# A change to a kernel

A Trainium2 kernel in raw Bass. Each change is traced through the code before it is run; then its result is given, and at the end why.

## The inputs

From the reference program:

~~~python
D_MODEL = 1024
BATCH = 1
SEQ = 1024
DEPTH = 1
HEAD_DIM = 64
BLOCK_Q = 128
NORM_EPS = 1e-6
NEG_INF = -1e30
ATTN_SCALE = HEAD_DIM ** -0.5
SWA_HEADS = 4
SWA_KV_HEADS = 2
SWA_GROUP = SWA_HEADS // SWA_KV_HEADS
SWA_WINDOW = 128
FOX_HEADS = 4
SB_HEADS = 4
DSA_HEADS = 4
IDX_HEADS = 4
IDX_DIM = 64
IDX_SCALE = IDX_DIM ** -0.5
DSA_TOPK_MAX = 256
T5_BUCKETS = 32
T5_MAX_DISTANCE = 128
T5_HEADS = SWA_HEADS + DSA_HEADS
N_BRANCHES = 4
BRANCH_WIDTH = 4 * HEAD_DIM
N_GROUPS = 4
EXPERTS_PER_GROUP = 8
N_EXPERTS = N_GROUPS * EXPERTS_PER_GROUP
EXPERT_FF = 512
TOP_K_IN_GROUP = 2
MOE_BLOCK = 128
IN_COLS = sum(IN_SPLITS)
kernel_name = 'hybrid_gated_swa_fox_stickbreak_dsa_hmoe'
_drawn_inputs = setup_inputs
def setup_inputs(seed: int = 0) -> dict:
    key = jax.random.key(seed)
    ks = jax.random.split(key, 17)
    f32 = jnp.float32
    nrm = lambda k, shp: jax.random.normal(k, shp, f32)
    return {
        'x': nrm(ks[0], (BATCH, SEQ, D_MODEL)),
        'norm_mix_g': 1.0 + 0.02 * nrm(ks[1], (DEPTH, D_MODEL)),
        'w_in': nrm(ks[2], (DEPTH, D_MODEL, IN_COLS)) * D_MODEL ** -0.5,
        'forget_bias': jax.random.uniform(ks[3], (DEPTH, FOX_HEADS), f32, 1.0, 5.0),
        'attn_sinks': 0.5 * nrm(ks[4], (DEPTH, SWA_HEADS)),
        'qk_gain': 1.0 + 0.02 * nrm(ks[5], (DEPTH, 3, 2, HEAD_DIM)),
        'w_branch': nrm(ks[6], (DEPTH, N_BRANCHES, BRANCH_WIDTH, D_MODEL)) * BRANCH_WIDTH ** -0.5,
        'w_out': nrm(ks[7], (DEPTH, D_MODEL, D_MODEL)) * D_MODEL ** -0.5,
        't5_table': 0.5 * nrm(ks[8], (T5_BUCKETS, T5_HEADS)),
        'norm_ffn_g': 1.0 + 0.02 * nrm(ks[9], (DEPTH, D_MODEL)),
        'w_router_group': nrm(ks[10], (DEPTH, D_MODEL, N_GROUPS)) * D_MODEL ** -0.5,
        'b_router_group': 0.01 * nrm(ks[11], (DEPTH, N_GROUPS)),
        'w_router_expert': nrm(ks[12], (DEPTH, D_MODEL, N_EXPERTS)) * D_MODEL ** -0.5,
        'b_router_expert': 0.01 * nrm(ks[13], (DEPTH, N_EXPERTS)),
        'w_expert_up': nrm(ks[14], (DEPTH, N_EXPERTS, D_MODEL, 2 * EXPERT_FF)) * D_MODEL ** -0.5,
        'w_expert_down': nrm(ks[15], (DEPTH, N_EXPERTS, EXPERT_FF, D_MODEL)) * EXPERT_FF ** -0.5,
    }
def setup_inputs(seed=0):
    import zlib
    import numpy as np
    out = dict(_drawn_inputs(seed))
    spreads = {}
    factors = {'attn_sinks': 200.0, 'qk_gain': 4.021, 'b_router_group': 10.437, 'b_router_expert': 3.004}
    for name, (base, spread) in spreads.items():
        noise = np.random.default_rng([zlib.crc32(name.encode()), seed]).standard_normal(out[name].shape)
        drawn = base * np.exp(spread * noise) if base else spread * noise
        out[name] = jnp.asarray(drawn.astype(out[name].dtype))
    for name, factor in factors.items():
        out[name] = (out[name] * factor).astype(out[name].dtype)
    return out
~~~

## The kernel

This version passes the check below. Parts that the changes do not touch are left out, as marked.

~~~python
from contextlib import ExitStack, contextmanager
import numpy as np
import concourse.bass as bass
from concourse import mybir
ALU = mybir.AluOpType
ACT = mybir.ActivationFunctionType
AX = mybir.AxisListType.X
F32 = mybir.dt.float32
FR = mybir.dt.float32r
BF16 = mybir.dt.bfloat16
I32 = mybir.dt.int32
U32 = mybir.dt.uint32
P = 128
D = 1024
T = 1024
KC = D // P
NT = T // P
HALF = 512
HD = 64
NH = 4
# ... lines 21 to 32 left out
BAND = 2 * P
# ... lines 34 to 37 left out
GROUPS, PER_GROUP, EXPERTS, FF = 4, 8, 32, 512
MAX_BLOCKS = 48
SLOTS = (MAX_BLOCKS + 4) * P
PAIR, RING, RAW = 2, 4, 12
UP_PAIRS, DOWN_PAIRS = KC // PAIR, FF // P // PAIR
PAIRS = UP_PAIRS + DOWN_PAIRS
# ... lines 44 to 47 left out
    def sem(name):
        made.append(nc.alloc_semaphore(name))
        return made[-1]
# ... lines 51 to 60 left out
def align_right(nc, c, name, size):
    gap = (nc.sbuf_top - size - PHASE) % LINE
    if gap:
        c.enter_context(nc.sbuf_tensor(name, [P, gap // 4], F32, side="right"))
def multiply(pe, out, lhs, rhs, after_first=None):
    for k, ((a_hi, a_lo), (b_hi, b_lo)) in enumerate(zip(lhs, rhs)):
# ... lines 67 to 69 left out
        if k == 0 and after_first is not None:
# ... lines 71 to 76 left out
def build(nc, a, out):
# ... lines 78 to 85 left out
    h2d = dram("h2d", (T, D))
    slots = dram("slots", (SLOTS, 2), I32)
    with ExitStack() as top:
        ident = top.enter_context(nc.sbuf_tensor("ident", [P, P], F32))
        lg = top.enter_context(nc.sbuf_tensor("lg", [P, NT, 36], F32))
        sem = top.enter_context(semaphores(nc))
        ring = WeightRing(nc, sem, next_address(nc))
        landed = [[sem(f"{name}_stored{s}") for s in range(2)] for name in ("x2", "h2")]
        g_stored = [sem(f"gates_stored{s}") for s in range(2)]
        with ExitStack() as joint:
            with ExitStack() as mem:
# ... lines 97 to 110 left out
                mix(nc, a, joint_sem, block, logged, ident, lg, slots_qk, selm, sel_at, oh_at, oh, ol, qkh, qkl, vtok, crow,
                    gatesT, out, h2d, landed, ring, g_stored)
            ring.add_parts(nc, top)
            eblk = top.enter_context(nc.sbuf_tensor("eblk", [1, MAX_BLOCKS + 2], I32))
            pairs = top.enter_context(nc.sbuf_tensor("pairs", [1, 1], I32))
            route_and_experts(nc, a, joint_sem, block, logged, ident, lg, eblk, pairs, slots, h2d, out, ring, landed)
class GateStream:
    def __init__(self, nc, c, sem):
        sb = lambda n, s, d=F32: c.enter_context(nc.sbuf_tensor(n, s, d))
        self.raw = [sb(f"gs_raw{s}", [P, KC * P]) for s in range(3)]
# ... lines 121 to 125 left out
        self.w_loaded = [sem(f"gs_w_loaded{s}") for s in range(3)]
        self.stored = sem("gs_stored")
        self.w_high = sem("gs_w_high")
        self.w_low = sem("gs_w_low")
V_ROWS = 3
V_PIECES = 4 + -(-KC // V_ROWS)
GATE_PIECE = V_PIECES + QK_CHUNKS
# ... lines 133 to 136 left out
def project(nc, a, ident, hT, stream, selm, sel_at, qkh, qkl, vtok):
# ... lines 138 to 141 left out
    with ExitStack() as c:
        sb = lambda n, s, d=F32: c.enter_context(nc.sbuf_tensor(n, s, d))
        sem = c.enter_context(semaphores(nc))
        raw, wh, wl = stream.raw, stream.wh, stream.wl
        w_loaded, w_high, w_low = stream.w_loaded, stream.w_high, stream.w_low
        xt = [sb(f"pj_x{s}", [P, D]) for s in range(3)]
        g = sb("pj_g", [P, D])
# ... lines 149 to 157 left out
        over_vh = lambda name, n, cols, d=F32: nc.alloc_sbuf_tensor_at(name, [P, cols], d, offset=vh_at + n * HALF * 4)
# ... lines 159 to 220 left out
        def parts_of(p):
            if p >= V_PIECES:
                c = p - V_PIECES
                return flat(wh[c % 2][:, :, :]), flat(wl[c % 2][:, :, :]), raw[p % 3][:, :]
            if p < 4:
                return flat(vh[:, 2 * p:2 * p + 2, :]), flat(vl[:, 2 * p:2 * p + 2, :]), raw[p % 3][:, 0:2 * V0]
            j = (p - 4) * V_ROWS
            n = min(V_ROWS, KC - j)
            return vh1[:, j:j + n, :], vl1[:, j:j + n, :], raw[p % 3][:, 0:n * V1].rearrange("p (k n) -> p k n", k=n)
        @block.sync
        def _(sp):
# ... lines 232 to 235 left out
            def load(p):
                if p >= 3:
                    sp.wait_ge(w_low, p - 2)
                if p < 4:
                    src, n = a["w_v0"][p], 2 * V0
                elif p < V_PIECES:
                    j = (p - 4) * V_ROWS
                    n = min(V_ROWS, KC - j) * V1
                    src = a["w_v1"][:, j * V1:j * V1 + n]
                elif p < GATE_PIECE:
                    src, n = a["w_qk"][p - V_PIECES], KC * P
                else:
                    src, n = a["w_gate"][p - GATE_PIECE], KC * P
                sp.dma_start(raw[p % 3][:, 0:n], src).then_inc(w_loaded[p % 3], 16)
            def store_v(n):
                half, t = divmod(n, NT)
                sp.wait_ge(v_evacuated, v_evacuations(n))
                f, w = (n_ // HD * (HD + 1) for n_ in ((0, V_SIDE[0]) if half == 0 else V_SIDE))
# ... lines 254 to 259 left out
            sp.dma_start(g[:, :], a["norm_mix_g"].to_broadcast([P, D])).then_inc(g_loaded, 16)
# ... lines 261 to 281 left out
            for k in range(QK_CHUNKS):
# ... lines 283 to 285 left out
                if k == IDX_Q + 1:
                    sp.wait_ge(stored, 32 * (IDX_Q + 2))
                    sp.wait_ge(v_multiplied, 2 * NT)
                    for part, qk in enumerate((qkh, qkl)):
                        rows = slice(part * HD, (part + 1) * HD)
                        sp.dma_start(iq[rows, :, :].bitcast(F32), qk[IDX_Q * P:(IDX_Q + 2) * P, :].rearrange(
                            "(h d) t -> d h t", d=HD)).then_inc(idx_loaded, 16)
                        for half in range(2):
                            sp.dma_start(ik[half * HD:(half + 1) * HD, part, :].bitcast(F32),
# ... lines 295 to 298 left out
        def _(pool):
# ... lines 300 to 313 left out
            def low(p):
                pool.wait_ge(w_high, p + 1)
                hi, lo, src = parts_of(p)
                pool.tensor_tensor(lo, src, hi.bitcast(F32), ALU.subtract).then_inc(w_low, 1)
# ... lines 318 to 320 left out
        def _(act):
            act.preload_act_table_set("natural_log_exp_and_others")
            def root(t):
# ... lines 324 to 326 left out
                act.activation(ls[:, t:t + 1], ss[:, t:t + 1], ACT.Ln, scale=1.0 / D, bias=EPS).then_inc(x_act, 1)
# ... lines 328 to 332 left out
            def high(p):
                act.wait_ge(w_loaded[p % 3], 16 * (p // 3 + 1))
                if p >= V_PIECES + 2:
                    act.wait_ge(multiplied[1], p - V_PIECES - 1)
                hi, _, src = parts_of(p)
                act.activation(hi, src, ACT.Copy).then_inc(w_high, 1)
# ... lines 339 to 421 left out
        def _(dve):
# ... lines 423 to 445 left out
            def evacuate(k, h):
                cols = slice(h * HALF, (h + 1) * HALF)
# ... lines 448 to 450 left out
                if k == DSA_K:
                    dve.wait_ge(inverted, h + 1)
                    normal, plain = slice(0, HD), slice(HD, P)
# ... lines 454 to 519 left out
            assert rounds[0] == EARLY_ROUNDS, rounds
            dve.wait_ge(picked, 2 + 4 * EARLY_ROUNDS)
        @block.tensor
        def _(pe):
# ... lines 524 to 557 left out
            def half(k, h, between={}):
                pe.wait_ge(w_low, V_PIECES + k + 1)
# ... lines 560 to 563 left out
                cols = slice(h * HALF, (h + 1) * HALF)
# ... lines 565 to 573 left out
            def v_tile(n, halves, w, between={}):
                rows = slice(n % NT * P, (n % NT + 1) * P)
# ... lines 576 to 579 left out
                for q in range(KC):
                    if n == 0 and q % 2 == 0:
                        pe.wait_ge(w_low, q // 2 + 1)
                    pe.matmul(bank[:, 0:w], hT[0][:, q, rows], halves[0][:, q, :], start=(q == 0), stop=False)
                    pe.matmul(bank[:, 0:w], hT[0][:, q, rows], halves[1][:, q, :], start=False, stop=False)
                    last = pe.matmul(bank[:, 0:w], hT[1][:, q, rows], halves[0][:, q, :], start=False, stop=(q == KC - 1))
# ... lines 586 to 594 left out
            pe.wait_ge(w_low, V_PIECES)
            for n in range(NT, 2 * NT):
                v_tile(n, (vh1, vl1), V1)
            half(0, 0)
            half(0, 1, {3: turn_fg})
            half(1, 0, {6: lambda: means(0, 0)})
            half(1, 1, {1: lambda: means(0, 1)})
            for k in range(2, QK_CHUNKS):
# ... lines 603 to 610 left out
                for h in range(2):
                    half(k, h, hooks[h])
            pe.wait_ge(w_low, GATE_PIECE + 1)
            pe.wait_ge(rectified, len(UNITS))
            side = QK_CHUNKS % 2
            for h in range(2):
                cols = slice(h * HALF, (h + 1) * HALF)
                multiply(pe, si[:, cols], [(wh[side][:, q, :], wl[side][:, q, :]) for q in range(KC)],
                         [(hT[0][:, q, cols], hT[1][:, q, cols]) for q in range(KC)])
def select_and_gate(nc, a, hT, stream, slots, selm, sel_at, qkh, qkl, gatesT, crow, t5line, g_stored):
    with ExitStack() as c:
        sb = lambda n, s, d=F32: c.enter_context(nc.sbuf_tensor(n, s, d))
        sem = c.enter_context(semaphores(nc))
# ... lines 624 to 638 left out
        raw, wh, wl = stream.raw, stream.wh, stream.wl
        w_loaded, w_high, w_low = stream.w_loaded, stream.w_high, stream.w_low
# ... lines 641 to 663 left out
        place = lambda k: (GATE_PIECE + k) % 3
# ... lines 665 to 667 left out
        def _(sp):
            def load(k):
                sp.wait_ge(w_low, GATE_PIECE + k - 2)
                sp.dma_start(raw[place(k)][:, :], a["w_gate"][k]).then_inc(w_loaded[place(k)], 16)
# ... lines 672 to 694 left out
        def _(pool):
# ... lines 696 to 702 left out
            def low(k):
                pool.wait_ge(w_high, GATE_PIECE + k + 1)
                w2 = wh[side(k)][:, :, :].rearrange("p k n -> p (k n)")
                pool.tensor_tensor(wl[side(k)][:, :, :].rearrange("p k n -> p (k n)"), raw[place(k)][:, :],
                                   w2.bitcast(F32), ALU.subtract).then_inc(w_low, 1)
# ... lines 708 to 713 left out
            for v in range(2):
                for h in range(NH):
                    src = bass.AP(t5line.tensor, (v * NH + h) * T5_LINE, [[1, P], [1, BAND]])
                    pool.dma_start(reversed_[:, v * NH + h, :], src).then_inc(reversed_loaded, 16)
# ... lines 718 to 728 left out
            pool.wait_ge(w_low, GATE_PIECE + 9)
# ... lines 730 to 745 left out
        def _(act):
# ... lines 747 to 752 left out
            def high(k):
                act.wait_ge(w_loaded[place(k)], raw_count(k))
                act.wait_ge(gated, k * 2 - 2)
                act.activation(wh[side(k)][:, :, :], raw[place(k)][:, :].rearrange("p (k n) -> p k n", k=KC),
# ... lines 757 to 770 left out
        def _(dve):
# ... lines 772 to 793 left out
            for number, pair in enumerate(PICK_PAIRS):
                pick_rounds = TOPK // 8
                accs = [selm[:, sel_at[i]:sel_at[i] + i + 1, :].rearrange("p b k -> p (b k)") for i in pair]
                if number == 0:
                    pick_rounds -= EARLY_ROUNDS
                    dve.sem_inc(picked, 2)
# ... lines 800 to 804 left out
                with dve.Fori(0, pick_rounds) as rnd:
                    for j, acc in enumerate(accs):
                        dve.wait_ge(picked, rnd * 4 + n - 1 + j)
                        dve.sem_inc(wait_carrier, 1)
                        dve.max(top8[j][:, :], acc).then_inc(picked, 1)
                    for j, acc in enumerate(accs):
                        dve.wait_ge(picked, rnd * 4 + n + 1 + j)
                        dve.sem_inc(wait_carrier, 1)
# ... lines 813 to 818 left out
                if number == 1:
# ... lines 820 to 825 left out
                    for h in range(NH):
                        half = slice(h % 2 * BAND, (h % 2 + 1) * BAND)
                        dve.tensor_scalar(slots.t5[:, NH + h, :], tp[2 + h // 2][:, half], slots.far[:, h:h + 1], None,
# ... lines 829 to 834 left out
        def _(pe):
            pe.sem_inc(gated, 2)
            for k in range(NG):
                pe.wait_ge(w_low, GATE_PIECE + k + 1)
                for h in range(2):
# ... lines 840 to 843 left out
                    cols = slice(h * HALF, (h + 1) * HALF)
# ... lines 845 to 861 left out
        self.sem, self.n = sem, 0
# ... lines 863 to 913 left out
def load_head(sp, slots, H, qkh, qkl, crow):
# ... lines 915 to 919 left out
    for half in range(2):
        rows = slice(half * HD, (half + 1) * HD)
        sp.dma_start(slots.q[s][rows, :].bitcast(F32), q[half]).then_inc(slots.loaded[s], 16)
        sp.dma_start(slots.kh[s][rows, :].bitcast(F32), k[0]).then_inc(slots.loaded[s], 16)
        if kind != "fox":
            sp.dma_start(slots.kl[s][rows, :].bitcast(F32), k[1]).then_inc(slots.loaded[s], 16)
# ... lines 926 to 933 left out
def mix(nc, a, sem, block, logged, ident, lg, slots, selm, sel_at, oh_at, oh, ol, qkh, qkl, vtok, crow, gatesT, out, h2d, landed, ring, gates_stored):
# ... lines 935 to 938 left out
    def add_o_group(u, w):
        H, i = ATT_UNITS[w]
        order = TILES[HEADS[H][0]]
        if H % 2 == 1 and all(later // 4 != i // 4 for later in order[order.index(i) + 1:]):
# ... lines 943 to 959 left out
    with ExitStack() as c:
        sb = lambda n, s, d=F32: c.enter_context(nc.sbuf_tensor(n, s, d))
        slots.add(nc, c, (2, 3))
        over = lambda n, s, at, d=F32: nc.alloc_sbuf_tensor_at(n, s, d, offset=at)
# ... lines 964 to 1004 left out
        class Split:
            def __init__(self, name, high_at, low_at):
                self.raw = over(f"{name}_raw", [P, T], low_at)
# ... lines 1008 to 1017 left out
        in_oh = lambda name, n: over(name, [P, D], oh_at + n * ROW)
# ... lines 1019 to 1025 left out
        assert ring.raw_at[IN_ROUTE[1]] + 2 * ROW <= oh_at
        assert oh_at + 11 * ROW <= ring.raw_at[IN_ROUTE[2]] and ring.raw_at[IN_ROUTE[3]] + 2 * ROW <= oh_at + 2 * KC * ROW
# ... lines 1028 to 1092 left out
        def o_parts(g):
            pair, half, _ = groups[g][2]
            H = 2 * pair
            chunk = 2 * branch[HEADS[H][0]] + HEADS[H][1] // 2
            return [part_[:, chunk, half * HALF:(half + 1) * HALF] for part_ in (oh, ol, o_raw)]
        last_of = lambda kind: (KINDS.index(kind) + 1) * PER_KIND - 1
        @block.sync
        def _(sp):
            def load_v(kind):
                first, last = v_head(kind, 0) * (HD + 1), (v_head(kind, NH - 1) + 1) * (HD + 1)
                place, h = v_place[kind]
                at = h * (HD + 1)
                sp.dma_start(place[:, :, at:at + last - first], vtok[:, first:last].rearrange("(b p) d -> p b d", p=P)).then_inc(v_loaded[kind], 16)
            def load_wb(k):
                sp.dma_start(wb[k % 2].raw[:, :], a["w_br"][k]).then_inc(wb_loaded[k % 2], 16)
# ... lines 1108 to 1110 left out
            def load_wo(k):
                sp.dma_start(wo[k].raw[:, :], a["w_out"][:, k, :]).then_inc(wo_loaded[k], 16)
# ... lines 1113 to 1145 left out
                load_gate(n)
                if j == 1 and k + 1 <= 5:
                    load_wo(k + 1)
            sp.wait_ge(multiplied, NP - NB)
            load_wo(6)
            sp.wait_ge(multiplied, NP)
            load_wo(7)
            sp.dma_start(gcol[:, :], a["ffn_gain_cols"]).then_inc(small_loaded, 16)
            sp.dma_start(br[:, :], a["b_router"].to_broadcast([P, 36])).then_inc(small_loaded, 16)
            load_x(0)
            load_x(1)
            sp.dma_start(wr[:, :, :], a["w_router"]).then_inc(small_loaded, 16)
            sp.dma_start(g[:, :], a["norm_ffn_g"].to_broadcast([P, D])).then_inc(small_loaded, 16)
            for tile in range(NT):
                s = tile % 2
                sp.wait_ge(x2_made, tile + 1 + (tile == LAST))
                if tile + 2 < NT:
# ... lines 1163 to 1174 stand in the diff
                pool.memset(keep[s][:, T:T + 1], 1.0).then_inc(made, 1)
            pool.wait_ge(made, 2)
            for stored in gates_stored:
                pool.wait_ge(stored, 16 * NP // 2)
            slots.zero(pool, (2, 3))
            pool.wait_ge(slots.zeroed, 8)
            for n in o_group.values():
                after_group(pool, copied, n)
                hi, lo, raw = o_parts(n)
                pool.tensor_tensor(lo, raw, hi.bitcast(F32), ALU.subtract).then_inc(o_low, 1)
            for k in range(2, KC):
                pool.wait_ge(multiplied, NB * (k - 1))
                pool.dma_start(wb[k % 2].raw[:, :], a["w_br"][k]).then_inc(wb_late[k % 2], 16)
        @block.scalar
        def _(act):
            def soften(u):
# ... lines 1191 to 1214 left out
            def copy_turned(g, u):
# ... lines 1216 to 1218 left out
                if b is None:
                    hi, _, raw = o_parts(g)
                    act.activation(hi, flat(t_ps[g % 2]), ACT.Copy)
                    act.activation(raw, flat(t_ps[g % 2]), ACT.Copy).then_inc(done, 1)
# ... lines 1223 to 1226 left out
            def wb_hi(k):
# ... lines 1228 to 1231 left out
                act.activation(wb[k % 2].high[:, :], wb[k % 2].raw[:, :], ACT.Copy).then_inc(wb_high, 1)
            def wo_hi(k):
                act.wait_ge(wo_loaded[k], 16)
                act.activation(wo[k].high[:, :], wo[k].raw[:, :], ACT.Copy).then_inc(wo_high, 1)
# ... lines 1236 to 1276 left out
            for tile in range(LAST):
                square(tile, slice(0, D), ss[:, tile:tile + 1], tile + 1)
                act.wait_ge(squared, tile + 1)
                invert(tile, ss[:, tile:tile + 1], 1.0 / D, EPS)
                copy(tile, 0, KC, tile + 1)
            square(LAST, slice(0, HALF), ss[:, LAST:LAST + 1], NT)
            copy(LAST, 0, KC // 2, NT)
            square(LAST, slice(HALF, D), ss[:, NT:NT + 1], NT + 1)
            act.wait_ge(squared, NT + 1)
            act.wait_ge(half_mean, 1)
            invert(LAST, ss[:, NT:NT + 1], 1.0 / D, ss[:, LAST:LAST + 1])
            copy(LAST, KC // 2, KC, NT + 1)
        @block.vector
        def _(dve):
# ... lines 1291 to 1337 left out
            def finish(u):
# ... lines 1339 to 1342 left out
                place = o[:, i, H % 2 * HD:(H % 2 + 1) * HD]
# ... lines 1344 to 1350 left out
                dve.tensor_scalar(place, O[:, 0:HD], rden[u % 2][:, 0:1], None, ALU.mult).then_inc(done, 1)
            def low_part(pair):
                return dve.tensor_tensor(pair.low[:, :], pair.raw[:, :], pair.high[:, :].bitcast(F32), ALU.subtract)
# ... lines 1354 to 1432 left out
            for tile in range(LAST):
                if tile:
                    log(tile - 1)
                add_x(tile, slice(0, D), tile + 1)
# ... lines 1437 to 1440 left out
            add_x(LAST, slice(0, HALF), NT)
            dve.wait_ge(squared, NT)
            dve.tensor_scalar(ss[:, LAST:LAST + 1], ss[:, LAST:LAST + 1], 1.0 / D, EPS, ALU.mult, ALU.add).then_inc(half_mean, 1)
            add_x(LAST, slice(HALF, D), NT + 1)
# ... lines 1445 to 1447 left out
        def _(pe):
# ... lines 1449 to 1481 left out
            def turn_o(g):
                u, _, (pair, half, w) = groups[g]
                after(pe, finished, w)
                after_group(pe, copied, g - 2)
                for j in range(4):
                    last = pe.transpose(t_ps[g % 2][:, j, :], place_of(2 * pair)[:, half * 4 + j, :], ident[:, :])
# ... lines 1488 to 1512 left out
            def branch_product(n):
# ... lines 1514 to 1524 left out
                for h in range(2):
                    cols = slice(h * HALF, (h + 1) * HALF)
# ... lines 1527 to 1534 left out
            def partial(tile, k, h, first, final):
                s = tile % 2
                cols = slice(h * HALF, (h + 1) * HALF)
# ... lines 1538 to 1582 left out
            pe.wait_ge(x2_made, LAST - 1)
            for h in range(2):
                for k in range(KC):
                    last = partial(LAST, k, h, k == 0, k == KC - 1)
                    if k == KC - 1:
                        last.then_inc(projected, 1)
                    if h == 0 and k == 3:
                        turn_x2(LAST - 1, 0, KC, LAST)
                    if h == 1 and k == 1:
                        route(LAST - 1, 0, KC, LAST)
                    if h == 1 and k == 5:
                        turn_x2(LAST, 0, KC // 2, NT)
            turn_x2(LAST, KC // 2, KC, NT + 1)
            route(LAST, 0, KC // 2, NT)
            route(LAST, KC // 2, KC, NT + 1)
class WeightRing:
    ORDER = (2, 3, 0, 1, 6, 7, 8, 9, 4, 5, 10, 11)
# ... lines 1600 to 1608 stand in the diff
    def add_parts(self, nc, c):
        sb = lambda n, s, d=F32: c.enter_context(nc.sbuf_tensor(n, s, d))
        assert next_address(nc) == self.base
        sb("ex_raw_place", [P, (self.end - self.base) // 4])
        self.wh = [sb(f"ex_wh{r}", [P, PAIR, D], FR) for r in range(RING)]
# ... lines 1614 to 1623 stand in the diff
    dve.tensor_tensor(ring.wl[r][:, :, :], ring.raw[slot][:, :, :], ring.wh[r][:, :, :].bitcast(F32),
                      ALU.subtract).then_inc(ring.w_low, 1)
def route_and_experts(nc, a, sem, block, logged, ident, lg, eblk, pairs, slots, h2d, out, ring, landed):
    with ExitStack() as c:
        sb = lambda n, s, d=F32: c.enter_context(nc.sbuf_tensor(n, s, d))
        E8 = [P, NT, PER_GROUP]
        rank4 = sb("rt_rank4", [P, GROUPS])
        rank8 = sb("rt_rank8", [P, PER_GROUP])
        gs = sb("rt_gs", [P, NT, GROUPS])
        goh = sb("rt_goh", [P, NT, GROUPS])
        m0 = sb("rt_m0", [P, NT, 1])
        m1 = sb("rt_m1", [P, NT, 1])
        m2 = sb("rt_m2", [P, NT, 1])
        peak = sb("rt_peak", [P, NT, 1])
        gsum = sb("rt_gsum", [P, NT, 1])
        pg = sb("rt_pg", [P, NT, 1])
        ein = sb("rt_ein", E8)
# ... lines 1641 to 1645 left out
        full = sb("rt_full", [P, 2, NT, EXPERTS], BF16)
        ones = sb("rt_ones", [P, P], BF16)
        before = sb("rt_before", [P, P], BF16)
        steps = sb("rt_steps", [P, NT])
        count = sb("rt_count", [P, EXPERTS])
        nblk = sb("rt_nblk", [P, EXPERTS])
        bend = sb("rt_bend", [P, EXPERTS])
        base = sb("rt_base", [P, EXPERTS])
# ... lines 1654 to 1663 left out
        stride = sb("rt_stride", [P, EXPERTS])
        own = sb("rt_own", [P, 1])
        first = sb("rt_first", [P, EXPERTS])
        to_end = sb("rt_to_end", [P, EXPERTS])
        bcmp = sb("rt_bcmp", [P, EXPERTS])
        ebcol = sb("rt_ebcol", [P, 1])
        half = sb("rt_half", [1, 1])
# ... lines 1671 to 1674 left out
        wh, wl = ring.wh, ring.wl
        w_loaded, w_high, w_low, used = ring.w_loaded, ring.w_high, ring.w_low, ring.used
# ... lines 1677 to 1679 left out
        xg = [sb(f"ex_xg{s}", [P, D]) for s in range(2)]
        xa = [sb(f"ex_xa{s}", [P, D]) for s in range(2)]
# ... lines 1682 to 1691 left out
        yp = c.enter_context(nc.psum_tensor("ex_yp", [P, D], F32))
        ids_ps = c.enter_context(nc.psum_tensor("rt_ids", [P, FOUND, 2], F32))
        prod = xa[1][:, 0:2 * NT * EXPERTS].rearrange("p (k t e) -> p k t e", k=2, t=NT)
        by_group = xa[1][:, 512:768].rearrange("p (t q j) -> p t q j", t=NT, q=GROUPS)
        slot = xa[1][:, 768:1024].rearrange("p (t e) -> p t e", t=NT)
# ... lines 1697 to 1703 left out
        cmp = xa[1][:, 512:768].rearrange("p (e t) -> p e t", e=EXPERTS)
        ranks = yp[:, 0:NT * EXPERTS].rearrange("p (t e) -> p t e", t=NT)
        sums = yp[:, HALF:HALF + NT * EXPERTS].rearrange("p (t e) -> p t e", t=NT)
# ... lines 1707 to 1736 left out
        a_high = sem("ex_a_high")
        a_low = sem("ex_a_low")
        scaled = sem("ex_scaled")
        last_made = sem("ex_last_made")
        sv = slots.rearrange("(b p) a -> b p a", p=P)
        trips = lambda eng: eng.value_load(pairs[0:1, 0:1], min_val=EXPERTS // 2 - 1, max_val=MAX_BLOCKS // 2 - 1)
        position = lambda b, j: (b + 1) * PAIRS + j
        place = lambda s, j: ((s + 1) % 2 * PAIRS + j) % RAW
        SKIPPED = UP_PAIRS
        LAST_SLOT = place(1, PAIRS - 1)
        LAST_RING = LAST_SLOT % RING
        CONSTS = 16
        marks = {}
        @block.sync
        def _(sp):
            sp.wait_ge(logged, NT)
# ... lines 1753 to 1778 stand in the diff
            dve.sem_inc(scaled, 1)
            dve.sem_inc(ring.w_low, FIRST)
            done = [0]
            def step(ins):
                done[0] += 1
                ins.then_inc(d, 1)
                dve.wait_ge(d, done[0])
            bc = lambda ap, shape: ap.to_broadcast(shape)
            gate = [entry[:, k, :, 1:2].bitcast(F32) for k in range(2)]
            G4 = [P, NT, GROUPS]
            QJ = [P, NT, GROUPS, PER_GROUP]
            g = lg[:, :, 0:GROUPS]
            e = lg[:, :, GROUPS:GROUPS + EXPERTS].rearrange("p t (q j) -> p t q j", q=GROUPS)
            def first_max(oh, scores, top, rank, work, k):
                step(dve.tensor_tensor(work, scores, bc(top, [P, NT, k]), ALU.is_equal))
                step(dve.tensor_tensor(work, work, rank.unsqueeze(1).to_broadcast([P, NT, k]), ALU.mult))
# ... lines 1795 to 1819 left out
            S = [P, EXPERTS, NT]
# ... lines 1821 to 1828 left out
            E = [P, NT, EXPERTS]
            step(dve.scalar_tensor_tensor(slot, ranks, P - 0.5, base[:, :].unsqueeze(1).to_broadcast(E), ALU.is_ge, ALU.mult))
            step(dve.tensor_tensor(slot, slot, ranks, ALU.add))
            step(dve.tensor_tensor(slot, slot, first[:, :].unsqueeze(1).to_broadcast(E), ALU.add))
            step(dve.tensor_tensor(prod, full[:, :, :, :], slot.unsqueeze(1).to_broadcast([P, 2, NT, EXPERTS]), ALU.mult))
# ... lines 1834 to 1856 left out
            step(dve.tensor_tensor(halfc[:, :], bend[0:1, EXPERTS - 1:EXPERTS].to_broadcast([1, MAX_BLOCKS // 2]),
                                   evens[:, :], ALU.is_gt))
            step(dve.tensor_reduce(half[:, :], halfc[:, :], AX, ALU.add))
            step(dve.tensor_scalar(pairs[:, :], half[:, :], -1.0, None, ALU.add))
# ... lines 1861 to 1881 left out
            def low_in_route(p):
                dve.wait_ge(ring.w_high, p + 1)
                split_low(dve, ring, p, p % RING)
            def low(b, s, j, skipped=0):
                dve.wait_ge(w_high, position(b, j) + 1 - skipped)
                split_low(dve, ring, place(s, j), place(s, j) % RING)
# ... lines 1888 to 1897 left out
            low_in_route(IN_ROUTE[0])
            x_lo(0, 0)
            for p in IN_ROUTE[1:]:
# ... lines 1901 to 1905 left out
            gate_up(0, position(0, 0))
# ... lines 1907 to 1911 left out
            with dve.Fori(0, n) as it:
                for s in range(2):
# ... lines 1914 to 1920 left out
                    gate_up(b + 1, position(b, UP_PAIRS))
# ... lines 1922 to 1927 left out
            gate_up(n * 2 + 1, position(n * 2, UP_PAIRS))
            low(n * 2 + 1, 1, UP_PAIRS, SKIPPED)
            a_lo(n * 2 + 1, xh[0], xl[0])
            for i in range(PAIR):
                dve.wait_ge(w_high, position(n * 2 + 1, UP_PAIRS + 1) + 1 + i - SKIPPED)
                dve.tensor_tensor(wl[LAST_RING][:, i, :], ring.raw[LAST_SLOT][:, i, :],
                                  wh[LAST_RING][:, i, :].bitcast(F32), ALU.subtract).then_inc(w_low, 1)
        @block.gpsimd
        def _(pool):
# ... lines 1937 to 1947 left out
            pool.wait_ge(zeroed, 5)
            const(pool.affine_select(out=before[:, :], in_=before[:, :], compare_op=ALU.is_gt, fill=0.0, base=0,
                                     pattern=[[1, P]], channel_multiplier=-1))
            const(pool.memset(ones[:, :], 1.0))
            const(pool.memset(steps[:, 0:1], 4.0 * T))
            const(pool.affine_select(out=own[:, :], in_=own[:, :], compare_op=ALU.is_ge, fill=0.0, base=EXPERTS - 1,
                                     pattern=[[0, 1]], channel_multiplier=-1))
            const(pool.iota(first[:, :], pattern=[[P, EXPERTS]], base=0, channel_multiplier=0, **F))
            const(pool.iota(to_end[:, :], pattern=[[-P, EXPERTS]], base=(EXPERTS - 1) * P, channel_multiplier=0, **F))
            const(pool.memset(stride[:, EXPERTS - 1:EXPERTS], 0.0))
            const(pool.iota(number[:, :, 0], pattern=[[0, NT]], base=-P, channel_multiplier=1, **F))
            const(pool.iota(number[:, :, 1], pattern=[[P, NT]], base=P - T, channel_multiplier=0, **F))
            const(pool.iota(spot[:, :], pattern=[[1, P]], base=0, channel_multiplier=0, **F))
            const(pool.iota(bcol[:, :], pattern=[[0, 1]], base=-EXPERTS, channel_multiplier=1, **F))
            const(pool.iota(evens[:, :], pattern=[[2, MAX_BLOCKS // 2]], base=-EXPERTS, channel_multiplier=0, **F))
            for q in range(2):
# ... lines 1964 to 1970 stand in the diff
            def load_ids(tile, b, loaded):
                pool.dma_start(tile[:, :], sv[bass.ds(b, 1)].rearrange("a p n -> p (a n)")).then_inc(loaded, 16)
            def gather(s, loads):
                pool.wait_ge(ids_x_loaded[s], loads)
                pool.sem_inc(wait_carrier, 1)
                pool.indirect_dma_start(xg[s][:, :], None, h2d[:, :],
                                        bass.IndirectOffsetOnAxis(ap=ids_x[s][:, 0:1], axis=0), **rows).then_inc(gathered[s], 16)
            def scatter(b, s, ids=None):
                pool.wait_ge(scaled, b + 2)
                pool.sem_inc(wait_carrier, 1)
                pool.indirect_dma_start(out[:, :], bass.IndirectOffsetOnAxis(
                    ap=ids_o[s][:, 0:1] if ids is None else ids, axis=0), xa[s][:, :], None, compute_op=ALU.add, **rows).then_inc(scattered[s], 16)
            def gather_found(b):
                pool.wait_ge(ids_ready, b + 1)
                pool.indirect_dma_start(xg[b % 2][:, :], None, h2d[:, :],
                                        bass.IndirectOffsetOnAxis(ap=found[:, b:b + 1], axis=0), **rows).then_inc(gathered[b % 2], 16)
# ... lines 1987 to 2008 left out
            def rows_ahead(b, s, it):
                pool.wait_ge(x_turned, b + 3)
                pool.sem_inc(wait_carrier, 1)
                gather(s, it * 16 + 16)
                pool.wait_ge(gathered[1 - s], it * 16 + 32 + 16 * s)
                pool.sem_inc(wait_carrier, 1)
                load_ids(ids_x[1 - s], b + 5, ids_x_loaded[1 - s])
            def next_list(b, s, it):
                pool.wait_ge(scattered[1 - s], it * 16 + 16 * s)
                pool.sem_inc(wait_carrier, 1)
# ... lines 2019 to 2031 left out
                    scatter(b, s)
            next_list(n * 2, 0, n)
            scatter(n * 2, 0)
            pool.wait_ge(scattered[0], n * 16 + 16)
            pool.sem_inc(wait_carrier, 1)
            scatter(n * 2 + 1, 1)
            pool.wait_ge(scattered[1], n * 16 + 16)
            pool.sem_inc(wait_carrier, 1)
            for s in range(2):
                pool.wait_ge(gathered[s], n * 16 + 32)
                pool.sem_inc(wait_carrier, 1)
            pool.wait_ge(ids_x_loaded[0], n * 16 + 16)
            pool.sem_inc(wait_carrier, 1)
        @block.scalar
        def _(act):
            act.wait_ge(logged, NT)
# ... lines 2048 to 2054 stand in the diff
            for p in IN_ROUTE[:3]:
                high_in_route(p)
            act.wait_ge(d, marks["ratio"])
            act.activation(rinv[:, :, :], ratio[:, :, :], ACT.Exp).then_inc(e_done, 1)
            high_in_route(IN_ROUTE[3])
            def find(b):
                for k in range(2):
                    for t in range(NT):
                        act.activation(at_spot[b][k][:, t, :], spot[:, :], ACT.Abs, scale=-1.0,
                                       bias=far[b][:, k, t:t + 1]).then_inc(measured, 1)
                for k in range(2):
                    act.wait_ge(measured, (b - 2) * 2 * NT + (k + 1) * NT)
                    last = act.activation(at_spot[b][k], at_spot[b][k], ACT.Relu, scale=-1.0, bias=1.0)
                last.then_inc(spotted, 1)
            act.wait_ge(consts, CONSTS)
            act.wait_ge(d, marks["far"])
# ... lines 2071 to 2077 stand in the diff
                return it * 16 + 16 + 16 * s
            def x_hi(b, s):
                act.wait_ge(x_turned, b + 1)
                act.activation(xh[s][:, :, :], xp[:, :, :], ACT.Copy).then_inc(x_high, 1)
            def silu(b):
                act.wait_ge(g_made, b + 1)
                act.activation(gl[:, :], gp[:, :], ACT.Silu).then_inc(silu_done, 1)
            def a_hi(b, high=ah):
                act.wait_ge(a_turned, b + 1)
                act.activation(high[:, 0:FC, :], ap_[:, :, :], ACT.Copy).then_inc(a_high, 1)
            def scale(b, s, it, last_down):
                if isinstance(it, int):
                    act.wait_ge(gates_ready, 1)
                    act.wait_ge(ids_summed, FOUND)
                    gates = gate_found[:, s:s + 1]
                else:
                    act.wait_ge(ids_o_loaded[s], it * 16)
# ... lines 2095 to 2108 left out
            def trip(it):
                for s in range(2):
                    b = it * 2 + s
                    high(b, s, 3, loads(it, s))
                    a_hi(b)
                    high(b, s, 4, loads(it, s))
                    high(b, s, 5, loads(it, s))
                    x_hi(b + 2, s)
                    high(b + 1, 1 - s, 0, loads(it + s, 1 - s))
                    silu(b + 1)
                    high(b + 1, 1 - s, 1, loads(it + s, 1 - s))
                    high(b + 1, 1 - s, 2, loads(it + s, 1 - s))
                    scale(b, s, it, position(b, PAIRS))
            trip(0)
            with act.Fori(1, n) as it:
                trip(it)
            high(n * 2, 0, 3, loads(n, 0))
            a_hi(n * 2)
# ... lines 2127 to 2133 stand in the diff
            silu(n * 2 + 1)
            a_hi(n * 2 + 1, xh[0])
            last_wait(UP_PAIRS + 1)
            for i in range(PAIR):
                act.activation(wh[LAST_RING][:, i, :], ring.raw[LAST_SLOT][:, i, :], ACT.Copy).then_inc(w_high, 1)
            scale(n * 2, 0, n, position(n * 2, PAIRS))
            act.wait_ge(ids_o_loaded[1], n * 16)
            act.wait_ge(scattered[1], n * 16)
            for h, bank in enumerate((gp, upp)):
                act.wait_ge(last_made, h + 1)
                last = act.activation(xa[1][:, h * HALF:(h + 1) * HALF], bank[:, :], ACT.Copy,
                                      scale=ids_o[1][:, 1:2].bitcast(F32))
            last.then_inc(scaled, 1)
        @block.tensor
        def _(pe):
            pe.wait_ge(logged, NT)
            pe.sem_inc(ring.used, FIRST)
# ... lines 2151 to 2158 left out
            for t in range(NT - 1):
                for k in range(2):
                    earlier = full[:, k, t:t + 1, :].to_broadcast([P, NT - 1 - t, EXPERTS])
# ... lines 2162 to 2199 left out
            def products(r, banks, left, k0, j, last_pair, made=None):
                hi, lo = left
                for i in range(PAIR):
                    k = k0 + i
                    final = last_pair and i == PAIR - 1
                    for h, bank in enumerate(banks):
                        cols = slice(h * HALF, (h + 1) * HALF)
# ... lines 2207 to 2209 left out
                        if final and made is not None and h == 0:
                            last.then_inc(made, 1)
                last.then_inc(used, 1)
            def up(b, s, first, r0, between=None):
# ... lines 2214 to 2216 left out
                for j in range(UP_PAIRS):
                    pe.wait_ge(w_low, first + j + 1)
                    products((r0 + j) % RING, (gp[:, :], upp[:, :]), (xh[s], xl[s]), j * PAIR, j, j == UP_PAIRS - 1, g_made)
                    if between is not None:
                        between(j)
            def down(b, s, between=None):
                pe.wait_ge(a_low, b + 1)
                pe.wait_ge(scaled, b + 1)
                for j in range(UP_PAIRS, PAIRS):
                    pe.wait_ge(w_low, position(b, j) + 1)
                    products(place(s, j) % RING, (yp[:, 0:HALF], yp[:, HALF:D]), (ah, al), (j - UP_PAIRS) * PAIR, j, j == PAIRS - 1)
                    if between is not None:
# ... lines 2229 to 2249 left out
            with pe.Fori(0, n) as it:
                for s in range(2):
                    b = it * 2 + s
                    up(b + 1, 1 - s, position(b, 0), place(s, 0), lambda j: turn_x(b + 2, s, it * 16 + 32) if j == 1 else None)
                    down(b, s)
                    turn_a(b + 1)
            up(n * 2 + 1, 1, position(n * 2, 0), place(0, 0))
            down(n * 2, 0, lambda j: turn_a(n * 2 + 1) if j == UP_PAIRS else None)
            pe.wait_ge(a_low, n * 2 + 2)
            pe.wait_ge(w_low, position(n * 2 + 1, UP_PAIRS) + 1 - SKIPPED)
            for k in range(FC):
                r = place(1, UP_PAIRS + k // PAIR) % RING
                if k >= PAIR:
                    pe.wait_ge(w_low, position(n * 2 + 1, UP_PAIRS + 1) + 1 + k - PAIR - SKIPPED)
                for h, bank in enumerate((gp[:, :], upp[:, :])):
                    cols = slice(h * HALF, (h + 1) * HALF)
                    pe.matmul(bank, xh[0][:, k, :], wh[r][:, k % PAIR, cols], start=(k == 0), stop=False)
                    pe.matmul(bank, xh[0][:, k, :], wl[r][:, k % PAIR, cols], start=False, stop=False)
                    last = pe.matmul(bank, xl[0][:, k, :], wh[r][:, k % PAIR, cols], start=False, stop=(k == FC - 1))
                    if k == FC - 1:
                        last.then_inc(last_made, 1)
def lay_out(inputs):
    offs = np.cumsum([0, 256, 128, 128, 256, 256, 256, 4, 256, 256, 256, 256, 64, 64, 256, 64, 4, 4096])
    (a_q, a_k, a_v, f_q, f_k, f_v, f_g, s_q, s_k, s_v, d_q, d_k, d_v, i_q, i_k, i_w, gates) = offs[:-1]
    w = np.asarray(inputs["w_in"])[0]
    rows = lambda m: np.ascontiguousarray(m.reshape(-1, P, m.shape[-1]).transpose(1, 0, 2))
    zeros = lambda n: np.zeros((D, n), w.dtype)
    cols = [w[:, d_k:d_k + 64], w[:, i_k:i_k + 64], w[:, i_q:i_q + 256], w[:, a_q:a_q + 384], w[:, f_q:f_q + 512],
            w[:, d_q:d_q + 256], w[:, s_q:s_q + 512]]
    w_qk = np.concatenate(cols, 1).reshape(KC, P, QK_CHUNKS, P).transpose(2, 1, 0, 3).reshape(QK_CHUNKS, P, KC * P)
    w_v = np.concatenate([w[:, f_v:f_v + 256], w[:, s_v:s_v + 256], w[:, a_v:a_v + 128], w[:, d_v:d_v + 64],
                          w[:, f_g:f_g + NH], w[:, i_w:i_w + NH]], 1)
    w_v0 = w_v[:, 0:V_SIDE[0]].reshape(4, 2, P, V_SIDE[0]).transpose(0, 2, 1, 3).reshape(4, P, 2 * V_SIDE[0])
    w_v1 = rows(w_v[:, V_SIDE[0]:]).reshape(P, -1)
    w_gate = w[:, gates:].reshape(KC, P, 4, KC, P).transpose(3, 2, 1, 0, 4).reshape(4 * KC, P, KC * P)
    w_br = np.asarray(inputs["w_branch"])[0].reshape(4, 2, P, KC, P).transpose(3, 2, 0, 1, 4)
    g = np.asarray(inputs["qk_gain"])[0]
    gain_cols = np.ones((P, QK_CHUNKS), g.dtype)
    for m, (q, k) in enumerate(((SWA_Q, SWA_K), (FOX_Q, FOX_K), (DSA_Q, DSA_K))):
        gain_cols[:, q:q + 2] = np.tile(g[m, 0], 2)[:, None]
        gain_cols[:, k:k + 2 if m == 1 else k + 1] = np.tile(g[m, 1], 2)[:, None]
    gain_cols[HD:, DSA_K] = 1
    gain_cols[:, IDX_Q:IDX_Q + 2] = SCALE
    gain_cols[:, SB_Q:SB_Q + 2] = SCALE
    onehot = np.zeros((N_BUCKETS + 1, 2, T5_LINE), g.dtype)
    for m in range(BAND + P - 1):
        dist = BAND - 1 - m
        n = max(dist, 1)
        large = 16 + int(np.log(np.float32(n) / 16) / np.log(8.0) * 16) if n >= 16 else 0
        bucket = max(dist, 0) if dist < 16 else min(large, N_BUCKETS - 1)
        onehot[N_BUCKETS if dist < 0 or dist >= P else bucket, 0, m] = 1
        onehot[N_BUCKETS if dist < 0 else bucket, 1, m] = 1
# ... lines 2302 to 2310 stand in the diff
        "w_qk": w_qk, "w_v0": w_v0, "w_v1": w_v1, "w_gate": w_gate, "w_br": w_br.reshape(KC, P, 4 * 2 * P), "gain_cols": gain_cols,
        "w_out": rows(np.asarray(inputs["w_out"])[0]),
        "forget_bias": np.asarray(inputs["forget_bias"]).reshape(NH, 1),
        "attn_sinks": np.asarray(inputs["attn_sinks"]).reshape(1, NH),
        "t5_table": inputs["t5_table"], "t5_onehot": onehot, "ones": np.ones((1, T), g.dtype),
        "ffn_gain_cols": np.asarray(inputs["norm_ffn_g"]).reshape(KC, P).T,
        "norm_ffn_g": np.asarray(inputs["norm_ffn_g"]).reshape(1, D),
        "w_router": rows(w_r), "b_router": b_r.reshape(1, 36),
        "w_expert": w_expert,
    }
    return {n: np.ascontiguousarray(v) for n, v in arrays.items()}
def kernel(**inputs):
    import concourse.bacc as bacc
    from concourse.bass_utils import run_bass_kernel_spmd
    nc = bacc.Bacc("TRN2", target_bir_lowering=False, num_devices=1)
    arrays = lay_out(inputs)
    a = {n: nc.dram_tensor(f"in_{n}", v.shape, mybir.dt.from_np(v.dtype), kind="ExternalInput").ap()
         for n, v in arrays.items()}
    out = nc.dram_tensor("out_x", (T, D), F32, kind="ExternalOutput").ap()
    build(nc, a, out)
    r = run_bass_kernel_spmd(nc, [{f"in_{n}": v for n, v in arrays.items()}], core_ids=[0])
    return r.results[0]["out_x"].reshape(1, T, D)
~~~

## The check

Each version is built for the chip and then run in the instruction-level simulator with its race detector on. The run must end, and the outputs must be finite and agree with the reference within bounds. A version can fail by a data race, a semaphore race, a deadlock, NaN or inf, wrong values, a read of memory that it has not written, or a refusal by the build. The simulator fills memory that was never written with NaN and refuses most reads of bytes that still belong to an earlier tile.

## Change 1, to the kernel above

~~~diff
--- before.py
+++ after.py
@@ -1163,12 +1163,11 @@
                     load_x(tile + 2)
                 sp.dma_start(tiles(out)[tile], x2[s][:, :]).then_inc(x2_stored[s], 16)
                 if tile == LAST:
-                    for j in range(UP_PAIRS, PAIRS):
-                        load_pair(sp, a, ring, PAIRS + j, 0, j)
+                    load_quad(sp, a, ring, PAIRS + UP_PAIRS, 0, UP_PAIRS // 2)
                 sp.wait_ge(h2_made, tile + 1)
                 sp.dma_start(tiles(h2d)[tile], h2[s][:, :]).then_inc(h2_stored[s], 16)
-                if 1 <= tile <= len(IN_ROUTE):
-                    load_pair(sp, a, ring, IN_ROUTE[tile - 1], 0, tile - 1)
+                if tile in (1, 3):
+                    load_quad(sp, a, ring, IN_ROUTE[tile - 1], 0, tile // 2)
         @block.gpsimd
         def _(pool):
             for s in range(2):
@@ -1600,9 +1599,12 @@
     def __init__(self, nc, sem, base):
         size = PAIR * D * 4
         self.raw_at = {g: base + n * size for n, g in enumerate(self.ORDER)}
-        self.raw = [nc.alloc_sbuf_tensor_at(f"ex_raw{g}", [P, PAIR, D], F32, offset=self.raw_at[g]) for g in range(RAW)]
+        assert all(self.raw_at[g + 1] == self.raw_at[g] + size for g in range(0, RAW, 2))
+        self.quads = [nc.alloc_sbuf_tensor_at(f"ex_raw{q}", [P, 2 * PAIR, D], F32, offset=self.raw_at[2 * q]) for q in range(RAW // 2)]
+        self.raw = [self.quads[g // 2][:, g % 2 * PAIR:(g % 2 + 1) * PAIR, :] for g in range(RAW)]
         self.base, self.end = base, base + RAW * size
-        self.w_loaded = [sem(f"ex_w_loaded{g}") for g in range(RAW)]
+        self.w_loaded = [sem(f"ex_w_loaded{q}") for q in range(RAW // 2)]
+        self.last_loaded = sem("ex_last_loaded")
         self.w_high = sem("ex_w_high")
         self.w_low = sem("ex_w_low")
         self.used = sem("ex_used")
@@ -1614,10 +1616,12 @@
         self.wl = [sb(f"ex_wl{r}", [P, PAIR, D], FR) for r in range(RING)]
 FIRST = 2
 IN_ROUTE = (2, 3, 4, 5)
-def load_pair(sp, a, ring, slot, e, j):
+def load_quad(sp, a, ring, slot, e, q, half=None):
     view = a["w_expert"]
     src = view[e] if isinstance(e, int) else view[bass.ds(e, 1)].rearrange("a j p f -> (a j) p f")
-    sp.dma_start(ring.raw[slot][:, :, :].rearrange("p k f -> p (k f)"), src[j]).then_inc(ring.w_loaded[slot], 16)
+    rows = slice(0, 2 * PAIR) if half is None else slice(half * PAIR, (half + 1) * PAIR)
+    sp.dma_start(ring.quads[slot // 2][:, rows, :].rearrange("p k f -> p (k f)"),
+                 src[q][:, rows.start * D:rows.stop * D]).then_inc(ring.last_loaded if half == 1 else ring.w_loaded[slot // 2], 16)
 def split_high(act, ring, slot, r):
     act.activation(ring.wh[r][:, :, :], ring.raw[slot][:, :, :], ACT.Copy).then_inc(ring.w_high, 1)
 def split_low(dve, ring, slot, r):
@@ -1753,26 +1757,26 @@
             for stored in landed:
                 for s in range(2):
                     sp.wait_ge(stored[s], 16 * NT // 2)
-            for j in range(UP_PAIRS):
-                load_pair(sp, a, ring, place(0, j), 1, j)
+            for j in range(0, UP_PAIRS, 2):
+                load_quad(sp, a, ring, place(0, j), 1, j // 2)
             sp.wait_ge(planned, 1)
             sp.wait_ge(gathered[0], 16)
             n = trips(sp)
             expert = lambda b: sp.value_load(eblk[0:1, bass.ds(b, 1)], min_val=0, max_val=EXPERTS - 1)
             def step(b, s):
                 e = expert(b + 1)
-                for j in range(PAIRS):
+                for j in range(0, PAIRS, 2):
                     if j == UP_PAIRS:
                         e = expert(b)
-                    sp.wait_ge(w_low, position(b, j) - RAW + 1)
-                    load_pair(sp, a, ring, place(s, j), e, j)
+                    sp.wait_ge(w_low, position(b, j + 1) - RAW + 1)
+                    load_quad(sp, a, ring, place(s, j), e, j // 2)
             with sp.Fori(0, n) as it:
                 step(it * 2 + 1, 1)
                 step(it * 2 + 2, 0)
             e = expert(n * 2 + 1)
             for j in range(UP_PAIRS, PAIRS):
                 sp.wait_ge(w_low, position(n * 2 + 1, j) - RAW + 1)
-                load_pair(sp, a, ring, place(1, j), e, j)
+                load_quad(sp, a, ring, place(1, j), e, j // 2, j % 2)
         @block.vector
         def _(dve):
             dve.wait_ge(logged, NT)
@@ -1964,7 +1968,6 @@
                 const(pool.iota(entry[:, q, :, 0], pattern=[[P, NT]], base=0, channel_multiplier=1))
             pool.dma_start(slots.rearrange("(p n) a -> p n a", p=P), empty[:, :, :]).then_inc(emptied, 16)
             pool.sem_inc(ring.w_loaded[0], 16)
-            pool.sem_inc(ring.w_loaded[1], 16)
             for tile in xg:
                 pool.memset(tile[:, :], 0.0).then_inc(cleared, 1)
             rows = dict(bounds_check=T - 1, oob_is_err=False)
@@ -2048,7 +2051,7 @@
             act.sem_inc(ring.w_high, FIRST)
             act.preload_act_table_set("natural_log_exp_and_others")
             def high_in_route(p):
-                act.wait_ge(ring.w_loaded[p], 16)
+                act.wait_ge(ring.w_loaded[p // 2], 16)
                 split_high(act, ring, p, p % RING)
             act.wait_ge(d, marks["group"])
             act.activation(gs[:, :, :], gs[:, :, :], ACT.Exp).then_inc(e_done, 1)
@@ -2071,7 +2074,7 @@
             find(2)
             act.preload_act_table_set("silu_and_others")
             def high(b, s, j, loads):
-                act.wait_ge(w_loaded[place(s, j)], loads)
+                act.wait_ge(w_loaded[place(s, j) // 2], loads)
                 act.wait_ge(used, position(b, j) - RING + 1)
                 split_high(act, ring, place(s, j), place(s, j) % RING)
             def loads(it, s):
@@ -2127,7 +2130,10 @@
             high(n * 2, 0, 4, loads(n, 0))
             high(n * 2, 0, 5, loads(n, 0))
             def last_wait(j):
-                act.wait_ge(w_loaded[place(1, j)], loads(n, 1))
+                if j == UP_PAIRS:
+                    act.wait_ge(w_loaded[place(1, j) // 2], loads(n, 1))
+                else:
+                    act.wait_ge(ring.last_loaded, 16)
                 act.wait_ge(used, position(n * 2, j - 1))
             last_wait(UP_PAIRS)
             split_high(act, ring, place(1, UP_PAIRS), place(1, UP_PAIRS) % RING)
@@ -2302,9 +2308,9 @@
     w_r = np.concatenate([np.asarray(inputs["w_router_group"])[0], np.asarray(inputs["w_router_expert"])[0],
                           zeros(P - GROUPS - EXPERTS)], 1)
     b_r = np.concatenate([np.asarray(inputs["b_router_group"])[0], np.asarray(inputs["b_router_expert"])[0]])
-    in_pairs = lambda m, n: np.asarray(m)[0].reshape(EXPERTS, n, PAIR, P, D).transpose(0, 1, 3, 2, 4)
-    w_expert = np.concatenate([in_pairs(inputs["w_expert_up"], UP_PAIRS), in_pairs(inputs["w_expert_down"], DOWN_PAIRS)],
-                              1).reshape(EXPERTS, PAIRS, P, PAIR * D)
+    in_quads = lambda m, n: np.asarray(m)[0].reshape(EXPERTS, n // 2, 2 * PAIR, P, D).transpose(0, 1, 3, 2, 4)
+    w_expert = np.concatenate([in_quads(inputs["w_expert_up"], UP_PAIRS), in_quads(inputs["w_expert_down"], DOWN_PAIRS)],
+                              1).reshape(EXPERTS, PAIRS // 2, P, 2 * PAIR * D)
     arrays = {
         "x": np.asarray(inputs["x"]).reshape(NT, P, D),
         "norm_mix_g": np.asarray(inputs["norm_mix_g"]).reshape(1, D),
~~~

### Trace

**1. The diff, hunk by hunk.**
- `mix` sync, tile == LAST: two pair loads (slots 10, 11) become one quad load; the slot 2..5 loads at tiles 1..4 become two quads at tiles 1 and 3.
- `WeightRing.__init__`: 12 raw tensors become 6 `quads` of [128, 4, 1024] F32; `raw[g]` becomes a view; 12 `w_loaded` become 6; `last_loaded` is new.
- `load_quad` replaces `load_pair`, with an optional `half`.
- Routing sync: the loads, the `w_low` wait thresholds and the final two loads.
- gpsimd: one `sem_inc` on `w_loaded[1]` removed.
- scalar: three waits re-indexed; `last_wait` branches.
- `lay_out`: `w_expert` becomes [32, 3, 128, 4096].

**2. Addresses.** `size` = 2·1024·4 = 8192 bytes. `ORDER = (2, 3, 0, 1, 6, 7, 8, 9, 4, 5, 10, 11)` gives offsets, in units of 8 KiB: slots 2,3 at 0,1; slots 0,1 at 2,3; slots 6,7 at 4,5; slots 8,9 at 6,7; slots 4,5 at 8,9; slots 10,11 at 10,11. Each even slot is followed by its odd neighbour, so the new assert holds for g = 0, 2, ..., 10. Quad q starts at `raw_at[2q]`, and `raw[g]` takes rows 0:2 or 2:4 of it. Each slot keeps its old bytes. `end` is unchanged, so there is no growth. `ring.raw[slot][:, :, :]` and `ring.raw[LAST_SLOT][:, i, :]` now slice an access pattern, whose dimensions are still [128, 2, 1024].

**3. Host layout.** Up: reshape (32, 2, 4, 128, 1024), then transpose to (e, q, p, k, f). Row chunk is 4q + k. Pair j = 2q + h previously held chunks 2j + i = 4q + 2h + i, which is now k = 2h + i, exactly the row of `raw` for the odd or even slot. Down: 512 = 1·4·128, so one quad, q = 2. The concatenation gives 3 quads of [128, 4096]. Loads use q = j // 2: 0, 1, 2. The destination view "p k f -> p (k f)" is [128, 4096] and the source is `src[q][:, 0:4096]`. For a half both sides are [128, 2048]. The shapes agree, and partitions stay in dim 0.

**4. The earlier loads in `mix`.** Old: slot 2 after `h2_made` >= 2, slot 3 after 3, slot 4 after 4, slot 5 after 5. New: slots 2,3 after 2 and slots 4,5 after 4. Does slot 3 or slot 5 now overwrite something live? `assert ring.raw_at[IN_ROUTE[1]] + 2 * ROW <= oh_at` places slots 2 and 3 wholly below `oh`. The second assert places slots 4 and 5 past row 11 of the oh/ol area. With 4 KiB rows these asserts bound `oh_at` between base + 16 KiB and base + 20 KiB. Slots 4,5, at base + 64..80 KiB, lie in the `ol` half. The branch products read `ol`, and the projection follows them, so `h2_made` >= 4 is past those reads.

For slot 3, the tenants below `oh_at` are in omitted lines. The printed tile work repeats per tile, with nothing shown that retires between tiles 1 and 2. Anything used by every tile would already have met the old slot 3 load, made with tiles 3..7 ahead. This closes only as far as the printed lines go; it is the residual risk.

**5. The LAST load.** Slots 10,11 were loaded back to back at the same point. `load_quad(..., PAIRS + UP_PAIRS = 10, 0, 2)` writes the same bytes at the same time. Closed.

**6. First counts of `w_loaded`.** Quads 1 and 2 get 16 from `IN_ROUTE[0]` = 2 and `IN_ROUTE[2]` = 4, quad 5 from the LAST load, and quads 3, 4 from `for j in range(0, UP_PAIRS, 2)` with `place(0, j)` = 6, 8 and q = 0, 1. Quad 0 has no first load; `pool.sem_inc(ring.w_loaded[0], 16)` stands in. Would the removed increment of `w_loaded[1]` have been needed? That index is now quad 1 (slots 2,3), which has a real load; leaving the increment would have made `high_in_route(2)` pass early. Removal is right.

Is the gpsimd increment ordered before the first quad 0 DMA? Sync waits `gathered[0]` >= 16, and that gather is issued by the same gpsimd queue after the increment. Closed.

**7. Steady counts.** In `step(it*2+1, 1)`, `place(1, j)` = 0, 2, 4 gives quads 0, 1, 2; in `step(it*2+2, 0)`, 6, 8, 10 gives quads 3, 4, 5. Each quad gains 16 per trip. Trip 0 on scalar: `high(0, 0, 3..5)` uses slots 9, 10, 11, needs 16, and the first loads give it. `high(1, 1, 0..2)` needs `loads(0, 1)` = 32 on quads 0, 0, 1: 16 plus the first loop load. `high(2, 0, 0)` needs `loads(1, 0)` = 32 on quad 3: 16 plus the `step(2, 0)` load. A middle trip it = 5, s = 1 needs 112 on quad 2: 16 + 6·16 = 112. Closed.

**8. Reuse of raw bytes.** A quad load must wait for both slots. `position(b, j + 1) - RAW + 1` for b = 1: j = 0 gives 13 - 11 = 2, met by `dve.sem_inc(ring.w_low, FIRST)`; j = 2 gives 4, the lows of slots 2,3; j = 4 gives 6, the lows of 4,5. For b = 2: 8, 10, 12. Each low waits on `w_high`, so both readers have finished. The Trainium skill warns that two DMAs in flight on one semaphore can mix their increments. Here the next load of a quad follows the lows of both slots, hence scalar's wait for the previous load. No mixing.

**9. Deadlock?** Could the later wait hold back a load needed for its own condition? Loading positions p, p+1 needs lows only through position p - 11 (+1 = p - 10 increments). Those use quads already loaded. `used` likewise lags by 4. No cycle.

**10. The tail.** The loop has loaded through `step(2n, 0)`. Then j = 4: wait `w_low` >= 12n + 16 - 11 = 12n + 5, the old slot 4 low at position 12n + 4. Only rows 0:2 are written, so slot 5 may still be read. j = 5: wait 12n + 6, rows 2:4. Half 0 increments `w_loaded[2]`: 16 + 16n + 16 = 16n + 32 = `loads(n, 1)`. Half 1 increments `last_loaded` once to 16, which `last_wait(5)` awaits.

Does half 0 confuse the preceding slot 5 wait? That wait on `w_loaded[2]` wants 16n + 16, which slot 4's high already saw reached, with that load complete in full for all four rows. An extra increment can reveal nothing premature. The halves are both in flight but on different semaphores. Closed.

**11. In-route waits.** `high_in_route(p)` for p = 2, 3, 4, 5 waits on [1], [1], [2], [2] >= 16. The next load of quad 1 needs `w_low` >= 4, after both highs. Quad 2 needs 6. Closed.

**12. DMA legality.** Sync issues F32 to F32, with no cast. Rows are 16 KiB contiguous over 128 partitions, far below 65,535 descriptors per engine. `last_loaded` is used by one DMA from zero.

**13. Weighing.** Layout, counts, reuse thresholds and the split tail agree at first, middle and last trips. The riskiest new access is the tail's half load beside a live slot 5, closed by `rows` and by `ring.last_loaded if half == 1`. The remaining doubt is the earlier slot 3 write over unseen tenants. The forecast is a pass.

Verdict before the run: it passes the check (chance of passing: 90 in 100).

### Result

The version passed the check. It also gave the right result on a Trainium2 chip.

## Why change 1 passed

A near version failed with a semaphore race:

~~~text
SemaphoreRace: Activation (I-12022) waits for semaphore $102 ex_w_loaded2 >= 272, which can be met by SP (I-11161) (incremented it to 272) and also by SP (I-11169) (incremented it to 288): on hardware the wait may pass after either.
~~~

From that version to this one:

~~~diff
--- before.py
+++ after.py
@@ -1605,4 +1605,5 @@
         self.base, self.end = base, base + RAW * size
         self.w_loaded = [sem(f"ex_w_loaded{q}") for q in range(RAW // 2)]
+        self.last_loaded = sem("ex_last_loaded")
         self.w_high = sem("ex_w_high")
         self.w_low = sem("ex_w_low")
@@ -1621,5 +1622,5 @@
     rows = slice(0, 2 * PAIR) if half is None else slice(half * PAIR, (half + 1) * PAIR)
     sp.dma_start(ring.quads[slot // 2][:, rows, :].rearrange("p k f -> p (k f)"),
-                 src[q][:, rows.start * D:rows.stop * D]).then_inc(ring.w_loaded[slot // 2], 16)
+                 src[q][:, rows.start * D:rows.stop * D]).then_inc(ring.last_loaded if half == 1 else ring.w_loaded[slot // 2], 16)
 def split_high(act, ring, slot, r):
     act.activation(ring.wh[r][:, :, :], ring.raw[slot][:, :, :], ACT.Copy).then_inc(ring.w_high, 1)
@@ -2130,5 +2131,8 @@
             high(n * 2, 0, 5, loads(n, 0))
             def last_wait(j):
-                act.wait_ge(w_loaded[place(1, j) // 2], loads(n, 1) + (j - UP_PAIRS) * 16)
+                if j == UP_PAIRS:
+                    act.wait_ge(w_loaded[place(1, j) // 2], loads(n, 1))
+                else:
+                    act.wait_ge(ring.last_loaded, 16)
                 act.wait_ge(used, position(n * 2, j - 1))
             last_wait(UP_PAIRS)
~~~

The easiest place to break was the tail. `load_quad(sp, a, ring, place(1, j), e, j // 2, j % 2)` issues two half loads into quad 2. Their conditions, `w_low` at 12n + 5 and 12n + 6, do not make the second wait for the first to land.

The near version put both halves on `ex_w_loaded2`. Its first tail wait asked for `loads(n, 1)` = 16n + 32, which is 272 at n = 15. The message says that SP's increment to 272 and its next one, to 288, can both meet that wait. These fit the two halves: 16n + 32 and 16n + 48.

The deciding rule comes from the message and the Trainium skill's DMA page: with two DMAs in flight on one semaphore, the later one's early engine completions can fill the earlier one's count. The first high could then read rows 0:2 before they had landed.

Here `ring.last_loaded if half == 1 else ring.w_loaded[slot // 2]` gives half 1 its own semaphore, used once. `act.wait_ge(ring.last_loaded, 16)` awaits it, and only half 0 can raise `w_loaded[2]` to 272. Whole-quad loads keep one semaphore safely, because each reload of a quad waits for the lows of both slots, which follow scalar's wait on the previous load. The kernel before the change had one semaphore per slot, so the two tail loads never shared one.

The trace in hindsight. The forecast was right. Step 10 decided it: half 0 brings `w_loaded[2]` to 16n + 32, half 1 brings only `last_loaded` to 16, and "different semaphores" is what the near version lacked. Recounting gives the same 16n + 16 for the earlier slot 5 wait, 112 at trip 5, and thresholds 2, 4, 6, then 8, 10, 12. Step 4 rested partly on left-out lines: the tenants under slot 3, now written one tile earlier, were not printed, and `ROW` was taken as 4 KiB. The simulator pass settles that doubt for the checker, and the chip run gave the right result.

To carry over. When one DMA is split into two that may be in flight together, check that no wait for the first half's count can be filled by the second half's increments; give the halves separate semaphores or order the second behind a wait for the first.
